# Transformer stack: gated first block, then MLA and MoBA layers with FFNs

A Trainium2 kernel in Tile, and a series of changes to it. Each change is traced through the code, then its result is given.

The kernel runs a first block with a gated side input, then two layers of attention (`mla`, then `moba`) and `ffn`, on 256 tokens held as two blocks of 128. Weights are loaded into "raw" slots (six) and split into high and low parts in `wh` and `wl` slots (four each), and three matmuls per product accumulate in PSUM tiles of tag "A" (four banks), "M" (three) or "V" (one). `modulation` queues 12 vectors in the order 1, 0, 2, 4, 3, 5 per layer, each as four units and a `fin`; `bg` and `units` take them from the queue between the main steps, `fetch` loads units ahead, and `bg_to` forces a vector to be complete. `halves` multiplies block 0, then block 1, calls `done(0)` between them and leaves `done(1)` as `pending` until a `flush`. Tile orders all engines from the reads and writes of each tile and hands out the slots of one tag in code order.

## The inputs

The reference program's inputs, by name, type and shape:

~~~text
x: float32 [1, 256, 1024]
p: float32 [1, 1, 256, 256]
w_in: float32 [1, 1024, 6736]
b_gate: float32 [1, 8]
conv_w: float32 [1, 4, 1024]
w_out: float32 [1, 1536, 1024]
norm_in: float32 [1, 1024]
m_norm: float32 [1, 1024]
rel_bias: float32 [32, 8]
w_ple: float32 [1, 256, 1024]
w_ple_gate: float32 [1, 1024, 1024]
norm_final: float32 [1024]
c_2: float32 [1, 1024]
positions_2: int32 [1, 256]
mod_w_2: float32 [2, 1024, 6144]
mod_b_2: float32 [2, 6144]
ln_g_2: float32 [2, 2, 1024]
ln_b_2: float32 [2, 2, 1024]
ffn_w_in_2: float32 [2, 1024, 5632]
ffn_conv_w_2: float32 [2, 3, 2816]
ffn_conv_b_2: float32 [2, 2816]
ffn_w_out_2: float32 [2, 2816, 1024]
mla_w_in_2: float32 [1, 1024, 576]
mla_q_norm_2: float32 [1, 256]
mla_w_uq_2: float32 [1, 256, 1536]
mla_kv_norm_2: float32 [1, 256]
mla_w_ukv_2: float32 [1, 256, 2048]
mla_w_o_2: float32 [1, 1024, 1024]
moba_w_in_2: float32 [1, 1024, 3072]
moba_w_o_2: float32 [1, 1024, 1024]
nsa_w_in_2: float32 [0, 1024, 2584]
nsa_cmp_pos_2: float32 [0, 2, 32, 128]
nsa_cmp_w1_2: float32 [0, 2, 4096, 128]
nsa_cmp_w2_2: float32 [0, 2, 128, 128]
nsa_w_o_2: float32 [0, 1024, 1024]
sb_w_in_2: float32 [0, 1024, 3072]
sb_w_o_2: float32 [0, 1024, 1024]
~~~

## The kernel

This version passes the check below. Parts that the changes do not touch are left out, as marked.

~~~python
import math
from contextlib import ExitStack, nullcontext
import numpy as np
import concourse.bass as bass
import concourse.tile as tile
from concourse import mybir
F32 = mybir.dt.float32
F32R = mybir.dt.float32r
I32 = mybir.dt.int32
AF = mybir.ActivationFunctionType
ALU = mybir.AluOpType
AX = mybir.AxisListType
PSUM = bass.MemoryType.PSUM
DRAM = bass.MemoryType.DRAM
P = 128
S = 256
D = 1024
KD = D // P
F = 2816
NF = F // P
BIG = 1.0e30
EPS = 1e-6
LN_EPS = 1e-5
ALPHA = 4.0 ** 0.25
N512 = (slice(0, 512), slice(512, 1024))
TAIL = (slice(0, 512), slice(512, 768), slice(768, 1024))
WARM = 15
LATE = 3
NW, NR = 4, 6
PS_BUFS = {"A": 4, "M": 3, "V": 1}
def blk(ap):
    return ap.rearrange("p (b c) -> p b c", b=2)
def rev(ap):
    return blk(ap)[:, :, ::-1]
class G:
    def __init__(self, ctx, tc, a):
        self.tc, self.nc, self.a = tc, tc.nc, a
        pool = lambda n, **kw: ctx.enter_context(tc.tile_pool(name=n, bufs=1, **kw))
        self.cp = pool("cp")
        self.sp = pool("stream")
        self.rp = pool("res")
        self.pp = pool("pp", space=PSUM)
        self.dp = pool("dp", space=DRAM)
        self.modrow = {}
        self.pending, self.marks, self.fed = None, [], {}
        self.queue, self.early, self.have = [], [], set()
        self.ahead = None
    def ps(self, name, tag):
        return self.pp.tile([P, 512], F32, tag=tag, bufs=PS_BUFS[tag], name="ps_" + name)
    def t1(self, name, dt=F32):
        return self.wk.tile([P, S], dt, tag="t1", bufs=18, name=name)
    def t3(self, name, dt=F32):
        return self.wk.tile([P, 3 * P], dt, tag="t3", bufs=8, name=name)
    def b2(self, name, dt=F32):
        return self.wk.tile([P, 512], dt, tag="b2", bufs=8, name=name)
    def b4(self, name):
        return self.wk.tile([P, D], F32, tag="b4", bufs=2, name=name)
    def col(self, n, name):
        return self.rp.tile([P, n], F32, tag=f"col{n}", bufs=16, name=name)
    def xt(self, name):
        return self.rp.tile([P, D], F32, tag="xt", bufs=2, name=name)
    def b4r(self, name):
        return self.wk.tile([P, D], F32, tag="row", bufs=3, name=name)
    def row(self, src, name):
        t = self.b4r("row_" + name)
        self.nc.sync.dma_start(t, src.to_broadcast([P, D]))
        return t
    def quad(self, name, dt=F32R):
        t = self.rp.tile([P, 4, S], dt, tag="xq", bufs=8, name=name)
        return [t[:, k, :] for k in range(4)]
    def xs(self, name):
        h, l = (sum((self.quad(f"{name}{p}{i}") for i in range(2)), []) for p in "hl")
        return list(zip(h, l))
    def bg(self, n=1, tensor=True):
        while self.queue and (n or self.queue[0][1] is None):
            load, mm, add, fin = self.queue.pop(0)
            if mm is None:
                fin()
                continue
            (mm if tensor else add)(self.early.pop(0) if self.early else load())
            n -= 1
    def fetch(self, n):
        while n and self.queue and self.queue[0][1] is None:
            self.queue.pop(0)[3]()
        units = [q for q in self.queue if q[1] is not None]
        for load, *_ in units[len(self.early):n]:
            self.early.append(load())
    def units(self, n):
        for _ in range(n):
            if self.queue and self.queue[0][1] is not None:
                load, mm, *_ = self.queue.pop(0)
                mm(self.early.pop(0) if self.early else load())
    def bg_to(self, i, m):
        while (i, m) not in self.have:
            self.bg()
    def flush(self):
        todo, self.pending = self.pending, None
        if todo is not None:
            todo()
    def after_marks(self, ctx):
        for ins in self.marks:
            ctx.enter_context(self.tc.issue_after(ins.ins))
    def raw(self, name):
        return self.sp.tile([P, 2 * D], F32, tag="raw", bufs=NR, name="raw_" + name)
    def wload(self, w, k0, nk, c0, n, name):
        raw = self.raw(name)
        rv = raw[:, 0:nk * n].rearrange("p (k c) -> p k c", k=nk)
        self.nc.sync.dma_start(rv, w[k0 * P:(k0 + nk) * P, c0:c0 + n].rearrange("(k p) c -> p k c", p=P))
        return rv
    def split(self, src, name, spare=False):
        shape = src.shape[1:]
        n = int(np.prod(shape))
        if spare:
            t = self.sp.tile([P, 2 * D], F32R, tag="raw", bufs=NR, name="ws_" + name)
            hv, lv = t[:, 0:n], t[:, D:D + n]
        else:
            h, l = (self.sp.tile([P, D], F32R, tag=t, bufs=NW, name=f"{t}_{name}") for t in ("wh", "wl"))
            hv, lv = h[:, 0:n], l[:, 0:n]
        if len(shape) == 2:
            hv, lv = (t.rearrange("p (a b) -> p a b", a=shape[0]) for t in (hv, lv))
        self.nc.scalar.copy(hv, src)
        self.nc.vector.tensor_tensor(lv, src, hv.bitcast(F32), op=ALU.subtract)
        return hv, lv
    def hilo(self, src, name, to=None):
        h, l = to or (self.t1(name + "h", F32R), self.t1(name + "l", F32R))
        self.nc.scalar.copy(h, src)
        self.last = self.nc.vector.tensor_tensor(l, src, h.bitcast(F32), op=ALU.subtract)
        return h, l
    def mm3(self, ps, wh, wl, xh, xl, start, stop, chk=False):
        T = self.nc.tensor
        T.matmul(ps, wh, xh, start=start, stop=False, skip_group_check=chk)
        T.matmul(ps, wh, xl, start=False, stop=False, skip_group_check=chk)
        T.matmul(ps, wl, xh, start=False, stop=stop, skip_group_check=chk)
    def mm3t(self, ps, xh, xl, wh, wl, start, stop):
        T = self.nc.tensor
        T.matmul(ps, xh, wh, start=start, stop=False)
        T.matmul(ps, xh, wl, start=False, stop=False)
        return T.matmul(ps, xl, wh, start=False, stop=stop)
    def proj(self, w, c0, n, x, name, tag="M", korder=None):
        K = len(x)
# ... lines 141 to 143 left out
        for c in range(0, n, per):
            rv = self.wload(w, 0, K, c0 + c * P, per * P, f"{name}{c}")
            for j in range(per):
                ps = self.ps(f"{name}{c + j}", tag)
                for kk in parts:
                    wh, wl = self.split(rv[:, kk[0]:kk[0] + len(kk), j * P:(j + 1) * P], f"{name}{c + j}_{kk[0]}")
                    for i, k in enumerate(kk):
                        self.mm3(ps[:, 0:S], wh[:, i], wl[:, i], *x[k], k == ks[0], k == ks[-1])
                yield c + j, ps[:, 0:S]
    def proj_tok(self, w, c0, n, x, out, name, tick):
        K = len(x)
        for c in range(0, n, 512):
            pst = [self.ps(f"{name}{c}_{tb}", "M") for tb in range(2)]
            for k4 in range(0, K, 4):
                rv = self.wload(w, k4, 4, c0 + c, 512, f"{name}{c}_{k4}")
                for k2 in range(0, 4, 2):
                    wh, wl = self.split(rv[:, k2:k2 + 2, :], f"{name}{c}_{k4}_{k2}")
                    for kk in range(2):
                        k = k4 + k2 + kk
                        for tb in range(2):
                            t = slice(tb * P, (tb + 1) * P)
                            self.mm3t(pst[tb], x[k][0][:, t], x[k][1][:, t], wh[:, kk], wl[:, kk], k == 0, k == K - 1)
                    tick()
            for tb in range(2):
                self.nc.scalar.copy(out[tb][:, c:c + 512], pst[tb])
    def halves(self, load, ks, x, acc, width, name, ends, done=None, fill=0, by_column=False, pre=None):
        ws = {}
        for i, k in enumerate(ks):
            with ExitStack() as ctx:
                if k != ends[0]:
                    self.after_marks(ctx)
                ws[k] = self.split(load(k), f"{name}{k}", i >= NW)
        if pre is not None:
            pre()
        self.fetch(fill)
        orders = []
        for tb in range(2):
            cols = list(enumerate(width[tb]))
            late = ks if by_column and tb else ks[-2:]
            orders.append([(k, n, c) for k in ks[:-len(late)] for n, c in cols] + [(k, n, c) for n, c in cols for k in late])
        ins = self.turned = None
        for tb in range(2):
            t = slice(tb * P, (tb + 1) * P)
            first = ins
            for i, (k, n, c) in enumerate(orders[tb]):
                with ExitStack() as ctx:
                    if first is not None and done is not None:
                        ctx.enter_context(self.tc.issue_after(first.ins))
                        if self.turned is not None and not by_column and i >= len(orders[tb]) - LATE:
                            ctx.enter_context(self.tc.issue_after(self.turned.ins))
                    wh, wl = ws[k]
                    ins = self.mm3t(acc(tb, n), x[k][0][:, t], x[k][1][:, t], wh[:, c], wl[:, c], k == ends[0], k == ends[1])
            if tb == 0:
                self.flush()
            if done is not None and tb == 0:
                done(0)
        if fill:
            with self.tc.issue_after(ins.ins):
                self.units(fill)
        if done is not None:
            self.pending = lambda: done(1)
    def tokens(self, w, x, groups, acc, done, name, c0=0, width=None, fill=0, by_column=False, pre=None, load=None):
        width = (N512, TAIL) if by_column else (width or N512,) * 2
        load = load or self.loader(w, c0, width[0][-1].stop, name)
        for ks in groups:
            end = (done, fill, by_column, pre) if ks is groups[-1] else ()
            self.halves(load, ks, x, acc, width, name, (groups[0][0], groups[-1][-1]), *end)
    def loader(self, w, c0, n, name):
        got = {}
        def load(k):
            if k not in got:
                k0 = k - k % 2
                rv = self.wload(w, k0, 2, c0, n, f"{name}{k0}")
                got[k0], got[k0 + 1] = rv[:, 0, :], rv[:, 1, :]
            return got[k]
        return load
    def pair(self, name, tag="A", third="M"):
        got = {}
        def acc(tb, n, w=512):
            if (tb, n) not in got:
                got[tb, n] = self.ps(f"{name}{tb}{n}", tag if n < 2 else third)
            return got[tb, n][:, 0:w]
        return acc
    def rsqrt(self, v, name, gain=1.0):
        n = v.shape[-1]
        y = self.col(n, name + "y")
        if gain != 1.0:
            self.nc.vector.tensor_scalar(y, v, 1.0 / (gain * gain), None, op0=ALU.mult)
            v = y
        self.nc.gpsimd.tensor_tensor(y, v, self.mhalf[:, 0:n], op=ALU.pow)
        return y
    def softmax(self, lg, pr, ps, mb, scale, name):
        V = self.nc.vector
# ... lines 237 to 242 left out
    def colsum(self, ps, q, src, c, start, stop):
        self.nc.tensor.matmul(ps[32 * q:32 * q + 32, c:c + S], self.ones[:, 0:32], src, start=start, stop=stop,
                              skip_group_check=True, tile_position=(0, 32 * q))
# ... lines 246 to 254 left out
    def feed(self, src, tbs, ks, scale, shift, x, name):
        A, V = self.nc.scalar, self.nc.vector
        n = P * len(tbs)
        per = 512 // n
        for i, k in enumerate(ks):
            if i % per == 0:
                ps = self.ps(f"{name}{tbs[0]}{k}", "M")
                for j in range(per):
                    for e, tb in enumerate(tbs):
                        kk = ks[i + j] * P
                        self.turned = self.nc.tensor.transpose(ps[:, j * n + e * P:j * n + (e + 1) * P], src[tb][:, kk:kk + P], self.ident)
            t = slice(tbs[0] * P, tbs[0] * P + n)
            tt = self.wk.tile([P, S], F32, tag="ft", bufs=2, name=f"{name}f{tbs[0]}{k}")[:, 0:n]
            h = x[k][0][:, t]
            v = ps[:, (i % per) * n:(i % per + 1) * n]
            ia = A.activation(h, v, AF.Identity, bias=shift[:, k:k + 1], scale=scale[:, k:k + 1])
            if len(tbs) == 1 and k % 2:
                V.tensor_scalar(tt, v, scale[:, k:k + 1], shift[:, k:k + 1], op0=ALU.mult, op1=ALU.add)
            else:
                A.activation(tt, v, AF.Identity, bias=shift[:, k:k + 1], scale=scale[:, k:k + 1])
            self.fed[k] = ia, V.tensor_tensor(x[k][1][:, t], tt, h.bitcast(F32), op=ALU.subtract)
    def mask(self, name, fill, base, cm, step, cmp=ALU.is_ge, pool=None):
        t = (pool or self.cp).tile([P, P], F32, tag=name, name=name)
        self.nc.gpsimd.memset(t, 0.0)
        self.nc.gpsimd.affine_select(t, t, [[step, P]], cmp, fill, base=base, channel_multiplier=cm)
        return t
    def rows(self, parts, name, queue=None):
        t = self.wk.tile([P, P], F32, tag="rows", bufs=3, name="rows" + name)
        n = 0
        for r in parts:
            (queue or self.nc.sync).dma_start(t[n:n + r.shape[0], :], r)
            n += r.shape[0]
        return t, n
    def columns(self, rows, name, tag):
        nc, (t, n) = self.nc, rows
        ps = self.ps("cols" + name, tag)
        nc.tensor.transpose(ps[:, 0:n], t[0:n, :], self.ident[0:n, 0:n])
        c = self.cp.tile([P, n], F32, tag="cols" + name, name="cols" + name)
        nc.vector.tensor_copy(c, ps[:, 0:n])
        return c
def vec(ap, s):
    return ap.rearrange(s, p=P)
def setup_first(g):
    nc, a = g.nc, g.a
    g.ident = g.mask("ident", 1.0, 0, 1, -1, cmp=ALU.not_equal)
    g.mhalf = g.cp.tile([P, 8], F32, tag="mhalf", name="mhalf")
    nc.gpsimd.memset(g.mhalf, -0.5)
    g.ones = g.cp.tile([P, P], F32, tag="ones", name="ones")
    nc.gpsimd.memset(g.ones, 1.0)
def setup_block1(g):
# ... lines 305 to 311 left out
    g.gbias = wk.tile([16, 1], F32, tag="gbias", name="gbias")
# ... lines 313 to 317 left out
    rb = wk.tile([32, 8], F32, tag="rb", name="rb")
# ... lines 319 to 324 left out
    scr = g.dp.tile([8, 384], F32, tag="relscr", name="relscr")
# ... lines 326 to 331 left out
def setup_block2(g):
    nc, a, cp = g.nc, g.a, g.cp
    V, A = nc.vector, nc.scalar
# ... lines 335 to 348 left out
    g.c = cp.tile([P, KD], F32, tag="c", name="c")
    V.scalar_tensor_tensor(g.c, th, 1.0, cc, op0=ALU.add, op1=ALU.mult)
def rope_tables(g):
    nc, a, cp = g.nc, g.a, g.cp
    V, A, G_ = nc.vector, nc.scalar, nc.gpsimd
# ... lines 354 to 357 left out
    invf = cp.tile([P, 1], F32, tag="invf", name="invf")
# ... lines 359 to 365 left out
    for name, turn, add in (("cos", 0.25, math.pi / 2), ("sin", 0.0, 0.0)):
# ... lines 367 to 377 left out
        t = cp.tile([P, S], F32, tag=name, name=name)
        A.activation(t, r, AF.Sin)
        g.trig.append(t)
    g.perm = cp.tile([P, P], F32, tag="perm", name="perm")
# ... lines 382 to 385 left out
    g.cm2 = cp.tile([P, S], F32, tag="cm2", name="cm2")
    G_.memset(g.cm2, 0.0)
    G_.affine_select(g.cm2[:, P:S], g.cm2[:, P:S], [[-1, P]], ALU.is_ge, -BIG, base=0, channel_multiplier=1)
    poc = cp.tile([P, 2], I32, tag="poc", name="poc")
    with nc.allow_non_contiguous_dma("one column of positions"):
        nc.sync.dma_start(poc, a["positions_2"][0].rearrange("(b p) -> p b", p=P))
    pocf = cp.tile([P, 2], F32, tag="pocf", name="pocf")
    g.tc.keep_in_program_order(V.tensor_copy(pocf, poc))
    g.dist = []
    for tb in range(2):
        n = (tb + 1) * P
        d = cp.tile([P, n], F32, tag=f"dist{tb}", name=f"dist{tb}")
# ... lines 398 to 403 left out
def block1(g):
    nc, a = g.nc, g.a
    V, A, T, G_ = nc.vector, nc.scalar, nc.tensor, nc.gpsimd
# ... lines 407 to 410 left out
    with g.tc.manual_schedule():
# ... lines 412 to 417 left out
        def parts_w(k, n, e):
            c, o = k // 2, slice(512 * (k % 2), 512 * (k % 2 + n))
            if k % 2 == 0 and e == 0:
                ws.append([g.sp.tile([P, D], F32R, tag=t, bufs=NW, name=f"{t}_ixq{c}") for t in ("wh", "wl")])
# ... lines 422 to 450 left out
        def trans(k, tb):
            o = (k % 2) * S + tb * P
            T.transpose(pst[k // 2][:, o:o + P], xs[tb][:, k * P:(k + 1) * P], g.ident)
# ... lines 454 to 501 left out
    def side():
# ... lines 503 to 523 left out
        mscr = g.dp.tile([4, S], F32, tag="mscr", name="mscr")
# ... lines 525 to 550 left out
        gcol = g.wk.tile([P, 2, 8], F32, tag="gcol", name="gcol")
        V.tensor_copy(gcol, ps[:, 0:16].rearrange("p (b c) -> p b c", b=2))
        en = g.wk.tile([P, 2, 4], F32, tag="en", name="en")
# ... lines 554 to 658 left out
        den, var = (g.wk.tile([P, 2, 4], F32, tag=n, name=n) for n in ("den", "mvar"))
# ... lines 660 to 681 left out
    iw = g.wk.tile([P, 2, 8], F32, tag="iw", name="iw")
    steps = side()
    n_tick = [0]
    def tick():
        next(steps, None)
        n_tick[0] += 1
        if n_tick[0] >= 16 and n_tick[0] % 2 == 0 and (0, 2) not in g.have:
            g.bg(tensor=n_tick[0] < 24)
# ... lines 690 to 742 left out
    for k in range(2):
        for tb in range(2):
            T.transpose(ps[:, k * S + tb * P:k * S + (tb + 1) * P], pin[:, tb, k * P:(k + 1) * P], g.ident)
    pT = [g.hilo(ps[:, k * S:(k + 1) * S], f"pT{k}") for k in range(2)]
    pw = [g.b4(f"pw{tb}") for tb in range(2)]
    pacc = g.pair("pw", "M")
    def pdone(tb):
        for n, c in enumerate(N512):
            A.copy(pw[tb][:, c], pacc(tb, n))
    g.tokens(a["w_ple"][0], pT, [[0, 1]], pacc, pdone, "pw")
    g.flush()
    rope_tables(g)
    hl = g.xs("hl")
    wacc = g.pair("wo")
    def hdone(tb):
        for n, c in enumerate(N512):
            V.tensor_tensor(xt[tb][:, c], xt[tb][:, c], wacc(tb, n), op=ALU.add)
        pst = g.transposed(xt[tb], f"hT{tb}")
        t = slice(tb * P, (tb + 1) * P)
        for k in range(KD):
            o = pst[k // 4][:, (k % 4) * P:(k % 4 + 1) * P]
            A.copy(hl[k][0][:, t], o)
            V.tensor_tensor(hl[k][1][:, t], o, hl[k][0][:, t].bitcast(F32), op=ALU.subtract)
    g.tokens(a["w_out"][0], mix, [[8, 9], [10, 11], [0, 1], [2, 3], [4, 5, 6, 7]], wacc, hdone, "wo")
    return xt, hl, pw
def gated(g, xt, hl, pw):
    nc, a = g.nc, g.a
    V, A = nc.vector, nc.scalar
    gacc = g.pair("pg")
    out = Norm(g, "fn")
    nf = g.row(a["norm_final"].rearrange("(o d) -> o d", o=1), "nf")
    g.bg_to(0, 0)
    aff = affine(g, "af0", g.norm_final, None, g.mod[0][1], g.mod[0][0])
    def done(tb):
        h, ss = xt[tb], g.col(2, f"fss{tb}")
        for n, c in enumerate(N512):
            th = g.b2(f"pgt{tb}{n}")
            A.activation(th, gacc(tb, n), AF.Tanh, scale=0.5)
            V.scalar_tensor_tensor(th, th, 1.0, pw[tb][:, c], op0=ALU.add, op1=ALU.mult)
            V.scalar_tensor_tensor(h[:, c], th, 0.5, h[:, c], op0=ALU.mult, op1=ALU.add)
            ia = A.activation(th, h[:, c], AF.Square, accum_out=ss[:, n:n + 1])
        v = g.col(1, f"fnv{tb}")
        V.tensor_scalar(v, ss[:, 0:1], ss[:, 1:2], D * EPS, op0=ALU.add, op1=ALU.add)
        r = g.rsqrt(v, f"fnr{tb}", 32.0)
        iv = V.tensor_scalar(h[:, 0:512], h[:, 0:512], r, None, op0=ALU.mult)
        if tb == 0:
            g.marks = [ia, iv]
        A.mul(h[:, 512:1024], h[:, 512:1024], r)
        out.emit(g, h, tb, aff)
    g.tokens(a["w_ple_gate"][0], hl, [[0, 1], [2, 3, 4, 5, 6, 7]], gacc, done, "pg", fill=2)
    out.rows = nf, None
    return out
def modulation(g):
    nc, a = g.nc, g.a
    V, T = nc.vector, nc.tensor
    g.mod = [[None] * 6, [None] * 6]
    for i in range(2):
        for m in (1, 0, 2, 4, 3, 5):
            def load(k, i=i, m=m):
                return g.wload(a["mod_w_2"][i], k, 2, D * m, D, f"mod{i}{m}{k}")
            st = {"ps": None, "acc": None, "tensor": 0}
            def quads(st, lhs, v, stop, i=i, m=m):
                start = st["ps"] is None
                if start:
                    st["ps"] = g.ps(f"mod{i}{m}", "V")[:, 0:S]
                for j in range(4):
                    T.matmul(st["ps"][32 * j:32 * j + 32, :], lhs, v[:, S * j:S * j + S], start=start, stop=stop,
                             skip_group_check=True, tile_position=(0, 32 * j))
            def mm(rv, k, st=st, quads=quads):
                for e in range(2):
                    st["tensor"] += 1
                    quads(st, g.c[:, k + e:k + e + 1].to_broadcast([P, 32]), rv[:, e], st["tensor"] == KD)
            def add(rv, k, st=st, i=i, m=m):
                for e in range(2):
                    c = g.c[:, k + e:k + e + 1]
                    if st["acc"] is None:
                        st["acc"] = g.rp.tile([P, D], F32, tag="modacc", bufs=1, name=f"modacc{i}{m}")
                        nc.scalar.mul(st["acc"], rv[:, e], c)
                    else:
                        nc.vector.scalar_tensor_tensor(st["acc"], rv[:, e], c, st["acc"], op0=ALU.mult, op1=ALU.add)
            def fin(i=i, m=m, st=st, quads=quads):
                if st["acc"] is not None:
                    quads(st, g.ones[:, 0:32], st["acc"], True)
                t, mb = (g.rp.tile([P, S], F32, tag=n, name=f"{n}{i}{m}") for n in ("modr", "modb"))
                src = g.a["mod_b_2"]
                nc.sync.dma_start(mb, bass.AP(src.tensor, src.offset + (6 * i + m) * D, [[S, 4], [0, 32], [1, S]]))
                with ExitStack() as ctx:
                    g.after_marks(ctx)
                    V.scalar_tensor_tensor(t, st["ps"], 0.5, mb, op0=ALU.mult, op1=ALU.add)
                pt = g.ps(f"modt{i}{m}", "V")
                for b in range(2):
                    T.transpose(pt[:, b * P:(b + 1) * P], t[:, b * P:(b + 1) * P], g.ident)
                c = g.cp.tile([P, KD], F32, tag=f"mod{i}{m}", name=f"mod{i}{m}")
                V.tensor_copy(c.rearrange("p (j b) -> p b j", b=2), pt[:, 0:S].rearrange("p (b j r) -> p b j r", b=2, j=4)[:, :, :, 0])
                g.mod[i][m] = c
                if m in (2, 5):
                    scr = g.dp.tile([1, D], F32, tag=f"modscr{i}{m}", name=f"modscr{i}{m}")
                    nc.sync.dma_start(scr.rearrange("o (j c) -> (o j) c", j=4), t.rearrange("(j r) c -> j r c", r=32)[:, 0, :])
                    g.modrow[i, m] = scr
                g.have.add((i, m))
            for k in range(0, KD, 2):
                g.queue.append((lambda k=k, f=load: f(k), lambda rv, k=k, f=mm: f(rv, k), lambda rv, k=k, f=add: f(rv, k), None))
            g.queue.append((None, None, None, fin))
def affine(g, name, gain, shift, scale, offset):
    V = g.nc.vector
    s1, b1 = g.col(8, name + "s"), g.col(8, name + "b")
    V.scalar_tensor_tensor(s1, scale, 1.0, gain, op0=ALU.add, op1=ALU.mult)
    if shift is None:
        V.tensor_copy(b1, offset)
    else:
        V.scalar_tensor_tensor(b1, scale, 1.0, shift, op0=ALU.add, op1=ALU.mult)
        V.tensor_tensor(b1, b1, offset, op=ALU.add)
    return s1, b1
class Norm:
    def __init__(self, g, name, joint=False):
        self.g, self.name, self.joint = g, name, joint
        self.x = g.xs(name)
        self.r = [None, None]
    def emit(self, g, xh, tb, aff):
        self.r[tb] = xh
        lo, hi = list(range(4)), list(range(4, KD))
        if self.joint:
            todo = [((0, 1), lo + hi)] if tb else []
        else:
            todo = [((1,), lo), ((0,), hi), ((1,), hi)] if tb else [((0,), lo)]
        for tbs, ks in todo:
            g.feed(self.r, tbs, ks, *aff, self.x, self.name)
    def residual(self):
        def step(t, row, op):
            def run(ins):
                with self.g.tc.issue_after(ins.ins):
                    self.g.nc.vector.tensor_tensor(t, t, row, op=op)
            return run
        gain, shift = self.rows
        todo = []
        for tb in range(2):
            todo.append(step(self.r[tb], gain, ALU.mult))
            if shift is not None:
                todo.append(step(self.r[tb], shift, ALU.add))
        return todo
def residual_moments(g, name, z, acc, cols, scale, after):
    V = g.nc.vector
    st, mv = g.col(18, f"{name}st"), g.col(2, f"{name}mv")
    with ExitStack() as ctx:
        for ins in after:
            ctx.enter_context(g.tc.issue_after(ins.ins))
        for n, c in enumerate(cols):
            t = g.b2(f"{name}t{n}")[:, 0:c.stop - c.start]
            V.tensor_tensor(t, acc(n), scale[:, c], op=ALU.mult)
            V.scalar_tensor_tensor(z[:, c], z[:, c], ALPHA, t, op0=ALU.mult, op1=ALU.add)
            V.bn_stats(st[:, 6 * n:6 * n + 6], z[:, c])
        V.bn_aggr(mv, st[:, 0:6 * len(cols)])
    return mv[:, 0:1], mv[:, 1:2]
def rstd(g, name, var):
    v = g.col(1, f"{name}v")
    g.nc.vector.tensor_scalar(v, var, LN_EPS, None, op0=ALU.add)
    return g.rsqrt(v, f"{name}r")
def resid_ln(g, i, j, prev, nxt, name):
    nc, a = g.nc, g.a
    V, A = nc.vector, nc.scalar
    scale = g.row(g.modrow[i, (2, 5)[j]], name + "m")
    gain, shift = (g.row(a[n][i, j:j + 1, :], name + n) for n in ("ln_g_2", "ln_b_2"))
    out = Norm(g, name, j == 0)
    aff = affine(g, name + "a", g.ln_g[:, i, j, :], g.ln_b[:, i, j, :], *nxt)
    def done(tb, acc):
        z, h = prev[tb], f"{name}{tb}"
        cols = TAIL if tb and out.joint else N512
        after = g.marks if tb and not out.joint else ()
        mean, var = residual_moments(g, h, z, lambda n: acc(tb, n), cols, scale, after)
        r = rstd(g, h, var)
        nr = g.col(1, f"{h}nr")
        iv = V.scalar_tensor_tensor(nr, mean, -1.0, r, op0=ALU.mult, op1=ALU.mult)
        V.tensor_scalar(z[:, 0:512], z[:, 0:512], mean, r, op0=ALU.subtract, op1=ALU.mult)
        A.activation(z[:, 512:1024], z[:, 512:1024], AF.Identity, bias=nr, scale=r)
        if out.joint == bool(tb):
            g.marks = [iv]
        out.emit(g, z, tb, aff)
    out.rows = gain, shift
    return out, done
def last_ln(g, prev):
    nc, a = g.nc, g.a
    V, A = nc.vector, nc.scalar
    scale = g.row(g.modrow[1, 5], "endm")
    gain, shift = (g.row(a[n][1, 1:2, :], "end" + n) for n in ("ln_g_2", "ln_b_2"))
    marks = []
    def done(tb, acc):
        z, h = prev[tb], f"end{tb}"
        cols = TAIL if tb else N512
        mean, var = residual_moments(g, h, z, lambda n: acc(tb, n), cols, scale, marks)
        r = rstd(g, h, var)
        if tb:
            for c in cols:
                V.scalar_tensor_tensor(z[:, c], z[:, c], mean, gain[:, c], op0=ALU.subtract, op1=ALU.mult)
        else:
            nr = g.col(1, f"{h}nr")
            marks.append(V.scalar_tensor_tensor(nr, mean, -1.0, r, op0=ALU.mult, op1=ALU.mult))
        for c in cols:
            o = z[:, c]
            if tb:
                V.scalar_tensor_tensor(o, o, r, shift[:, c], op0=ALU.mult, op1=ALU.add)
            else:
                A.activation(o, o, AF.Identity, bias=nr, scale=r)
                nc.gpsimd.tensor_tensor(o, o, gain[:, c], op=ALU.mult)
                nc.gpsimd.tensor_tensor(o, o, shift[:, c], op=ALU.add)
            (nc.sync if tb else nc.scalar).dma_start(g.out[0, tb * P:(tb + 1) * P, c], o)
    return done
def heads(g, name, logits, bias, scale, vtok, tag, fill, n=8):
    T, A = g.nc.tensor, g.nc.scalar
# ... lines 951 to 977 left out
def mla(g, x, ln, early):
    nc, a = g.nc, g.a
    V, A, T = nc.vector, nc.scalar, nc.tensor
# ... lines 981 to 984 left out
    kx = g.t1("krx")
    def done(tb):
        pk, pq = lacc(tb, 1, 320), lacc(tb, 0, 256)
        ss = g.col(2, f"lss{tb}")
        junk = g.b2(f"lsq{tb}")
        A.activation(junk[:, 0:S], pk[:, 0:S], AF.Square, accum_out=ss[:, 0:1])
        ia = A.activation(junk[:, S:2 * S], pq, AF.Square, accum_out=ss[:, 1:2])
        V.tensor_scalar(ss, ss, 256.0 * EPS, None, op0=ALU.add)
        r = g.rsqrt(ss, f"lr{tb}", 16.0)
        lt = g.b4(f"lt{tb}")[:, 0:640]
        V.tensor_scalar(lt[:, 0:S], pk[:, 0:S], r[:, 0:1], None, op0=ALU.mult)
        iv = V.tensor_scalar(lt[:, S:2 * S], pq, r[:, 1:2], 192.0 ** -0.5, op0=ALU.mult, op1=ALU.mult)
        if tb == 0:
            g.marks = [ia, iv]
        for e in range(2):
            A.copy(lt[:, 512 + 64 * e:576 + 64 * e], pk[:, S:320])
        p1, p2 = g.ps(f"ltT{tb}", "M"), g.ps(f"ltR{tb}", "M")
        t = slice(tb * P, (tb + 1) * P)
        for e in range(5):
            T.transpose((p1[:, e * P:(e + 1) * P] if e < 4 else p2[:, 0:P]), lt[:, e * P:(e + 1) * P], g.ident)
        for e, (h_, l_) in enumerate(ck + cq):
            w_ = g.lat_norm[:, (2 + e) % 4:(2 + e) % 4 + 1]
            o = p1[:, e * P:(e + 1) * P]
            A.mul(h_[:, t], o, w_)
            V.scalar_tensor_tensor(l_[:, t], o, w_, h_[:, t].bitcast(F32), op0=ALU.mult, op1=ALU.subtract)
        A.copy(kx[:, t], p2[:, 0:P])
# ... lines 1011 to 1040 left out
    def units(hf):
        rv, raw = first.pop() if first else loads(hf)
        with ExitStack() as ctx:
            if hf == 0:
                g.after_marks(ctx)
            ws = [g.split(rv[:, k, :], f"ukv{hf}{k}") for k in range(2)]
        wv = [[t.rearrange("p (h c) -> p h c", h=4) for t in w_] for w_ in ws]
        pv = [g.ps(f"mlv{hf}{tb}", "M") for tb in range(2)]
        for tb in range(2):
            for k in range(2):
                t = slice(tb * P, (tb + 1) * P)
                o = pv[tb].rearrange("p (h c) -> p h c", h=4)
                g.mm3t(o, ck[k][0][:, t], ck[k][1][:, t], wv[k][0][:, :, P:S], wv[k][1][:, :, P:S], k == 0, k == 1)
            A.copy(vt[tb][:, 512 * hf:512 * hf + 512], pv[tb])
            yield
        for hh in range(4):
            h = 4 * hf + hh
            ps = g.ps(f"kn{h}", "M")
            for k in range(2):
                g.mm3(ps[:, 0:S], wv[k][0][:, hh, 0:P], wv[k][1][:, hh, 0:P], *ck[k], k == 0, k == 1)
            A.copy(kn[h], ps[:, 0:S])
            yield
        with ExitStack() as ctx:
            if hf == 0:
                g.after_marks(ctx)
            wq = [g.split(raw[:, k, :], f"uq{hf}{k}") for k in range(2)]
        for pr in range(2):
            ps = g.ps(f"qr{hf}{pr}", "M")
            for k in range(2):
                h_, l_ = (t[:, 512 + P * pr:512 + P * pr + P] for t in wq[k])
                g.mm3(ps[:, 0:S], h_, l_, *cq[k], k == 0, k == 1)
            xq = g.t1(f"qrx{hf}{pr}")
            V.tensor_copy(xq, ps[:, 0:S])
            yield
            qr[2 * hf + pr] = rope(xq, f"qr{hf}{pr}")
            for e in range(2):
                hh = 2 * pr + e
                h = 4 * hf + hh
                ps = g.ps(f"qn{h}", "M")
                for k in range(2):
                    h_, l_ = (t[:, hh * P:hh * P + P] for t in wq[k])
                    g.mm3(ps[:, 0:S], h_, l_, *cq[k], k == 0, k == 1)
                ins = V.tensor_copy(qn[h], ps[:, 0:S])
                if hf and rest:
                    rest.pop(0)(ins)
                yield
    for _ in units(0):
        pass
    later = units(1)
    def fill(st):
        for _ in range(4):
            next(later, None)
        if (0, 3) not in g.have:
            g.bg()
    def logits(h, out, tb):
        n = (tb + 1) * P
        T.matmul(out, qn[h][:, tb * P:n], kn[h][:, 0:n], start=True, stop=False)
        T.matmul(out, qr[h // 2][:, tb * P:n], kr[h % 2][:, 0:n], start=False, stop=True)
    o = heads(g, "mla", logits, (g.cm2[:, P:S], g.cm2), lambda h: 1.0, vt, "M", fill)
    n, done = ln()
    acc = g.pair("mlay")
    part = lambda tb, n: acc(tb, n, (N512, TAIL)[tb][n].stop - (N512, TAIL)[tb][n].start)
    g.tokens(a["mla_w_o_2"][0], o, [[0, 1], [2, 3], [4, 5, 6, 7]], part, lambda tb: done(tb, part), "mlay", fill=4, by_column=True)
    return n
def moba(g, x, ln, early):
    nc, a = g.nc, g.a
    A, T, V = nc.scalar, nc.tensor, nc.vector
    w = a["moba_w_in_2"][0]
    vacc = g.pair("mobav")
    load = g.ahead or g.loader(w, 2048, D, "mobav")
    vt = [g.b4(f"mobav{tb}") for tb in range(2)]
    def vdone(tb):
        for n, c in enumerate(N512):
            A.copy(vt[tb][:, c], vacc(tb, n))
    g.tokens(w, x, [[0, 1, 2, 3], [4, 5], [6, 7]], vacc, vdone, "mobav", c0=2048, load=load)
    g.flush()
    rest = early()
    q, k = [], []
    def units():
        for hp in range(4):
            for m, ps in g.proj(w, 256 * hp, 2, x, f"mobaq{hp}"):
                q.append(g.t1(f"mobaq{2 * hp + m}"))
                A.mul(q[-1], ps, 128.0 ** -0.5 * 2.0 ** (2 * hp + m + 1))
                yield
            for m, ps in g.proj(w, 1024 + 256 * hp, 2, x, f"mobak{hp}"):
                k.append(g.t1(f"mobak{2 * hp + m}"))
                A.copy(k[-1], ps)
                yield
    proj = units()
    for _ in range(5):
        next(proj)
    def fill(st):
        for _ in range(2):
            next(proj, None)
        if st >= 1 and rest:
            rest.pop(0)(g.smr)
        if (1, 3) not in g.have:
            g.bg()
    def logits(h, out, tb):
        n = (tb + 1) * P
        T.matmul(out, q[h][:, tb * P:n], k[h][:, 0:n], start=True, stop=True)
    o = heads(g, "moba", logits, g.dist, lambda h: 2.0 ** -(h + 1), vt, "V", fill)
    n, done = ln()
    acc = g.pair("mobay")
    part = lambda tb, n: acc(tb, n, (N512, TAIL)[tb][n].stop - (N512, TAIL)[tb][n].start)
    g.tokens(a["moba_w_o_2"][0], o, [[0, 1], [2, 3], [4, 5, 6, 7]], part, lambda tb: done(tb, part), "mobay", fill=4, by_column=True)
    return n
def ffn(g, i, x, ln, early):
    nc, a = g.nc, g.a
    V, A = nc.vector, nc.scalar
    w, wo = a["ffn_w_in_2"][i], a["ffn_w_out_2"][i]
    cw, cb = g.ffc[i], g.ffb[i]
    hid = [None] * NF
    def gate(n, pa):
        s = g.t1(f"fs{i}_{n}")
        A.activation(s, pa, AF.Identity, bias=cb[:, n:n + 1], scale=cw[:, 2, n:n + 1])
        V.scalar_tensor_tensor(s[:, 1:S], pa[:, 0:S - 1], cw[:, 1, n:n + 1], s[:, 1:S], op0=ALU.mult, op1=ALU.add)
        V.scalar_tensor_tensor(s[:, 2:S], pa[:, 0:S - 2], cw[:, 0, n:n + 1], s[:, 2:S], op0=ALU.mult, op1=ALU.add)
        A.activation(s, s, AF.Gelu_apprx_tanh)
        return s
    def hidden(n, e, pb):
        V.tensor_tensor(e, e, pb, op=ALU.mult)
        hid[n] = g.hilo(e, f"fo{i}_{n}", hid[n])
    g.flush()
    acc = [g.ps(f"fi{i}{n}", "A") for n in range(4)]
    for k2 in range(0, KD, 2):
        rv = g.raw(f"fi{i}_{k2}").rearrange("p (k e c) -> p k e c", k=2, e=2)
        for e in range(2):
            nc.sync.dma_start(rv[:, :, e, :], w[k2 * P:(k2 + 2) * P, e * F:e * F + 512].rearrange("(k p) c -> p k c", p=P))
        for j in range(2):
            k = k2 + j
            with ExitStack() as ctx:
                if True:
                    g.after_marks(ctx)
                if k >= 1:
                    for ins in g.fed[k - 1]:
                        ctx.enter_context(g.tc.issue_after(ins.ins))
                wh, wl = g.split(rv[:, j].rearrange("p e c -> p (e c)"), f"fi{i}_{k}")
            for n in range(4):
                for e in range(2):
                    c = slice(512 * e + n * P, 512 * e + (n + 1) * P)
                    g.mm3(acc[n][:, e * S:(e + 1) * S], wh[:, c], wl[:, c], *x[k], k == 0 and e == 0, k == KD - 1, chk=True)
    hid[0:8] = g.xs(f"fh{i}")
    hid[8:12] = [[g.t3(f"fh{i}{n}{p}", F32R)[:, 0:S] for p in "hl"] for n in range(4)]
    hid[12:15] = [[t[:, 0:S], t[:, S:2 * S]] for t in (g.b2(f"fh{i}{n}", F32R) for n in range(3))]
    for n in range(4):
        hidden(n, gate(n, acc[n][:, 0:S]), acc[n][:, S:2 * S])
    rest = early()
    todo = [0, 2]
    last = NF - (6, 8)[i]
    acc = g.pair(f"fy{i}", third="V")
    width = N512, TAIL if i else N512
    part = lambda tb, n: acc(tb, n, width[tb][n].stop - width[tb][n].start)
    load = g.loader(wo, 0, D, f"fo{i}_")
    ends = 0, NF - 1
    for c in range(4, NF, 2):
        ra = g.wload(w, 0, KD, c * P, 2 * P, f"fa{i}_{c}")
        rb = g.wload(w, 0, KD, F + c * P, 2 * P, f"fb{i}_{c}")
        gs = []
        for e, rv in enumerate((ra, rb)):
            ps = g.ps(f"f{i}{e}_{c}", "M")
            for j in range(2):
                wh, wl = g.split(rv[:, :, j * P:(j + 1) * P], f"f{i}{e}_{c + j}")
                for k in range(KD):
                    g.mm3(ps[:, j * S:(j + 1) * S], wh[:, k], wl[:, k], *x[k], k == 0, k == KD - 1)
            for j in range(2):
                o = ps[:, j * S:(j + 1) * S]
                hidden(c + j, gs[j], o) if e else gs.append(gate(c + j, o))
        todo.append(c)
        if c >= 6 and rest:
            rest.pop(0)(g.last)
        g.bg(2 if i == 0 and c < 16 else 1, tensor=False)
        if c == NF - 4:
            n, done = ln()
        while todo[0] < min(c, last):
            m = todo[0]
            ks = [k for k in (m, m + 1) if k < last]
            g.halves(load, ks, hid, part, width, f"fo{i}_", ends)
            todo = todo[1:]
    def pre():
        if i == 0:
            g.ahead = g.loader(a["moba_w_in_2"][0], 2048, D, "mobav")
            g.ahead(0), g.ahead(2)
    g.halves(load, list(range(last, NF)), hid, part, width, f"fo{i}_", ends, lambda tb: done(tb, part), 0 if i else 3, i == 1, pre)
    return n
def program(tc, a, out):
    with ExitStack() as ctx:
        g = G(ctx, tc, a)
        g.out = out
        g.wk = ctx.enter_context(tc.tile_pool(name="wk", bufs=1))
        h, hl, pw = block1(g)
        n = gated(g, h, hl, pw)
        for i in range(2):
            def mid(i=i, n=n):
                g.bg_to(i, 3)
                return resid_ln(g, i, 0, n.r, (g.mod[i][4], g.mod[i][3]), f"ln{i}0")
            n = (mla, moba)[i](g, n.x, mid, n.residual)
            def end(i=i, n=n):
                g.bg_to(i, 5)
                if i == 0:
                    g.bg_to(1, 0)
                    return resid_ln(g, 0, 1, n.r, (g.mod[1][1], g.mod[1][0]), "ln01")
                return None, last_ln(g, n.r)
            n = ffn(g, i, n.x, end, n.residual)
        g.flush()
_INS = ["x", "p", "w_in", "b_gate", "conv_w", "w_out", "norm_in", "m_norm", "rel_bias", "w_ple", "w_ple_gate", "norm_final",
# ... lines 1247 to 1249 left out
def constants():
# ... lines 1251 to 1255 left out
    return {"buckets": (np.arange(32)[:, None] == b[None, :]).astype(np.float32),
            "inv_freq": np.tile(f, 4).reshape(P, 1).astype(np.float32)}
def kernel(**inputs):
# ... lines 1259 to 1263 left out
    a = {n[3:-5]: nc.dram_tensor(n, v.shape, mybir.dt.from_np(v.dtype), kind="ExternalInput").ap() for n, v in arrays.items()}
    out = nc.dram_tensor("out_0_dram", (1, S, D), F32, kind="ExternalOutput").ap()
# ... lines 1266 to 1270 left out
~~~

## The check

Each version is built for the chip and then run in the instruction-level simulator with its race detector on. The run must end, and the outputs must be finite and agree with the reference within bounds. A version can fail by a data race (a PSUM bank conflict among them), a semaphore race, a deadlock, NaN or inf, wrong values, a read of memory that it has not written, or a refusal by the build. The simulator fills memory that was never written with NaN and refuses most reads of bytes that still belong to an earlier tile. Tile gives a tile its slot at its first write; tiles of one tag take their slots in the order in which the code first writes them, while other ready work may be reordered; a deadlock over slots is found when the kernel is built.

## Change 1, to the kernel above

~~~diff
--- before.py
+++ after.py
@@ -166,13 +166,13 @@
                     tick()
             for tb in range(2):
                 self.nc.scalar.copy(out[tb][:, c:c + 512], pst[tb])
-    def halves(self, load, ks, x, acc, width, name, ends, done=None, fill=0, by_column=False, pre=None):
+    def halves(self, load, ks, x, acc, width, name, ends, done=None, fill=0, by_column=False, pre=None, spare=0):
         ws = {}
         for i, k in enumerate(ks):
             with ExitStack() as ctx:
                 if k != ends[0]:
                     self.after_marks(ctx)
-                ws[k] = self.split(load(k), f"{name}{k}", i >= NW)
+                ws[k] = self.split(load(k), f"{name}{k}", i < spare or i >= NW)
         if pre is not None:
             pre()
         self.fetch(fill)
@@ -202,12 +202,15 @@
                 self.units(fill)
         if done is not None:
             self.pending = lambda: done(1)
-    def tokens(self, w, x, groups, acc, done, name, c0=0, width=None, fill=0, by_column=False, pre=None, load=None):
+    def tokens(self, w, x, groups, acc, done, name, c0=0, width=None, fill=0, by_column=False, pre=None, load=None, spare=0, each=None):
         width = (N512, TAIL) if by_column else (width or N512,) * 2
         load = load or self.loader(w, c0, width[0][-1].stop, name)
         for ks in groups:
-            end = (done, fill, by_column, pre) if ks is groups[-1] else ()
+            end = (done, fill, by_column, pre) if ks is groups[-1] else (None, 0, False, None, spare)
             self.halves(load, ks, x, acc, width, name, (groups[0][0], groups[-1][-1]), *end)
+            spare = 0
+            if each is not None and ks is not groups[-1]:
+                each()
     def loader(self, w, c0, n, name):
         got = {}
         def load(k):
@@ -763,7 +766,8 @@
             o = pst[k // 4][:, (k % 4) * P:(k % 4 + 1) * P]
             A.copy(hl[k][0][:, t], o)
             V.tensor_tensor(hl[k][1][:, t], o, hl[k][0][:, t].bitcast(F32), op=ALU.subtract)
-    g.tokens(a["w_out"][0], mix, [[8, 9], [10, 11], [0, 1], [2, 3], [4, 5, 6, 7]], wacc, hdone, "wo")
+    g.tokens(a["w_out"][0], mix, [[8, 9], [10, 11], [0, 1], [2, 3], [4, 5, 6, 7]], wacc, hdone, "wo",
+             each=lambda: g.bg(tensor=False))
     return xt, hl, pw
 def gated(g, xt, hl, pw):
     nc, a = g.nc, g.a
@@ -789,7 +793,7 @@
             g.marks = [ia, iv]
         A.mul(h[:, 512:1024], h[:, 512:1024], r)
         out.emit(g, h, tb, aff)
-    g.tokens(a["w_ple_gate"][0], hl, [[0, 1], [2, 3, 4, 5, 6, 7]], gacc, done, "pg", fill=2)
+    g.tokens(a["w_ple_gate"][0], hl, [[0, 1], [2, 3, 4, 5, 6, 7]], gacc, done, "pg")
     out.rows = nf, None
     return out
 def modulation(g):
@@ -854,17 +858,14 @@
         V.tensor_tensor(b1, b1, offset, op=ALU.add)
     return s1, b1
 class Norm:
-    def __init__(self, g, name, joint=False):
-        self.g, self.name, self.joint = g, name, joint
+    def __init__(self, g, name):
+        self.g, self.name = g, name
         self.x = g.xs(name)
         self.r = [None, None]
     def emit(self, g, xh, tb, aff):
         self.r[tb] = xh
         lo, hi = list(range(4)), list(range(4, KD))
-        if self.joint:
-            todo = [((0, 1), lo + hi)] if tb else []
-        else:
-            todo = [((1,), lo), ((0,), hi), ((1,), hi)] if tb else [((0,), lo)]
+        todo = [((1,), lo), ((0,), hi), ((1,), hi)] if tb else [((0,), lo)]
         for tbs, ks in todo:
             g.feed(self.r, tbs, ks, *aff, self.x, self.name)
     def residual(self):
@@ -902,19 +903,19 @@
     V, A = nc.vector, nc.scalar
     scale = g.row(g.modrow[i, (2, 5)[j]], name + "m")
     gain, shift = (g.row(a[n][i, j:j + 1, :], name + n) for n in ("ln_g_2", "ln_b_2"))
-    out = Norm(g, name, j == 0)
+    out = Norm(g, name)
     aff = affine(g, name + "a", g.ln_g[:, i, j, :], g.ln_b[:, i, j, :], *nxt)
     def done(tb, acc):
         z, h = prev[tb], f"{name}{tb}"
-        cols = TAIL if tb and out.joint else N512
-        after = g.marks if tb and not out.joint else ()
+        cols = TAIL if tb and j == 0 else N512
+        after = g.marks if tb else ()
         mean, var = residual_moments(g, h, z, lambda n: acc(tb, n), cols, scale, after)
         r = rstd(g, h, var)
         nr = g.col(1, f"{h}nr")
         iv = V.scalar_tensor_tensor(nr, mean, -1.0, r, op0=ALU.mult, op1=ALU.mult)
         V.tensor_scalar(z[:, 0:512], z[:, 0:512], mean, r, op0=ALU.subtract, op1=ALU.mult)
         A.activation(z[:, 512:1024], z[:, 512:1024], AF.Identity, bias=nr, scale=r)
-        if out.joint == bool(tb):
+        if tb == 0:
             g.marks = [iv]
         out.emit(g, z, tb, aff)
     out.rows = gain, shift
@@ -1091,7 +1092,7 @@
         for _ in range(4):
             next(later, None)
         if (0, 3) not in g.have:
-            g.bg()
+            g.bg(0 if g.queue[0][1] is None else 1)
     def logits(h, out, tb):
         n = (tb + 1) * P
         T.matmul(out, qn[h][:, tb * P:n], kn[h][:, 0:n], start=True, stop=False)
@@ -1100,7 +1101,7 @@
     n, done = ln()
     acc = g.pair("mlay")
     part = lambda tb, n: acc(tb, n, (N512, TAIL)[tb][n].stop - (N512, TAIL)[tb][n].start)
-    g.tokens(a["mla_w_o_2"][0], o, [[0, 1], [2, 3], [4, 5, 6, 7]], part, lambda tb: done(tb, part), "mlay", fill=4, by_column=True)
+    g.tokens(a["mla_w_o_2"][0], o, [[0, 1], [2, 3], [4, 5, 6, 7]], part, lambda tb: done(tb, part), "mlay", by_column=True)
     return n
 def moba(g, x, ln, early):
     nc, a = g.nc, g.a
@@ -1134,8 +1135,8 @@
             next(proj, None)
         if st >= 1 and rest:
             rest.pop(0)(g.smr)
-        if (1, 3) not in g.have:
-            g.bg()
+        if st and (1, 3) not in g.have:
+            g.bg(0 if g.queue[0][1] is None else 1, tensor=False)
     def logits(h, out, tb):
         n = (tb + 1) * P
         T.matmul(out, q[h][:, tb * P:n], k[h][:, 0:n], start=True, stop=True)
@@ -1147,7 +1148,7 @@
     return n
 def ffn(g, i, x, ln, early):
     nc, a = g.nc, g.a
-    V, A = nc.vector, nc.scalar
+    V, A, T = nc.vector, nc.scalar, nc.tensor
     w, wo = a["ffn_w_in_2"][i], a["ffn_w_out_2"][i]
     cw, cb = g.ffc[i], g.ffb[i]
     hid = [None] * NF
~~~

The change drops the joint form of `Norm`, adds `spare` to `halves` and `spare` and `each` to `tokens`, and moves modulation units between `w_out`, `gated`, `mla` and `moba`. Two things are to be checked: whether every "V" bank that `quads` opens is read by `fin` without waiting on a later "V" tile, and whether every `x[k]` that `ffn` multiplies has been fed for both token blocks.

`mid` runs `g.bg_to(0, 3)` and the `fill` of `mla` stops at that vector, so 20 units are used when `ffn` starts. Its loop takes two at six values of `c` and one at three, which makes 35. The closing `self.units(fill)` takes unit 35 by `mm`, opens `mod12` and stops at the pending `fin`. In `moba`, `if st and (1, 3) not in g.have` runs that `fin` with `g.bg(0 ...)`. It closes the bank with `quads(st, g.ones[:, 0:32], st["acc"], True)` and reads it into `t` before it asks for `pt`. That read needs no new "V" slot, so "V" tiles of `heads` written later in the code wait for it, and not it for them. `mobay` takes units 44 to 47; their `fin` runs at `c` of 4, ahead of the first `fy1` write.

`emit` feeds block 0 of `lo` in `done(0)`, and `((1,), lo), ((0,), hi), ((1,), hi)` in `done(1)`. The first is traced inside `mlay`. `ffn` calls `g.flush()` before its first `g.mm3`, which traces the second. All eight `x[k]` hold both blocks when they are read.

Verdict: it passes the check.

Result: the version passed the check.

## Change 2, on top of change 1

~~~diff
--- before.py
+++ after.py
@@ -1162,30 +1162,31 @@
     def hidden(n, e, pb):
         V.tensor_tensor(e, e, pb, op=ALU.mult)
         hid[n] = g.hilo(e, f"fo{i}_{n}", hid[n])
+    facc = g.pair(f"fi{i}")
+    ft = [g.b4(f"fi{i}t{tb}") for tb in range(2)]
+    got = {}
+    def fload(k):
+        k2 = k - k % 2
+        if k2 not in got:
+            got[k2] = g.raw(f"fi{i}_{k2}").rearrange("p (k e c) -> p k e c", k=2, e=2)
+            for e in range(2):
+                nc.sync.dma_start(got[k2][:, :, e, :], w[k2 * P:(k2 + 2) * P, e * F:e * F + 512].rearrange("(k p) c -> p k c", p=P))
+        return got[k2][:, k % 2].rearrange("p e c -> p (e c)")
+    def fdone(tb):
+        for n, c in enumerate(N512):
+            A.copy(ft[tb][:, c], facc(tb, n))
+    g.tokens(None, x, [[0, 1, 2, 3], [4, 5, 6, 7]], facc, fdone, f"fi{i}_", load=fload, spare=2)
     g.flush()
-    acc = [g.ps(f"fi{i}{n}", "A") for n in range(4)]
-    for k2 in range(0, KD, 2):
-        rv = g.raw(f"fi{i}_{k2}").rearrange("p (k e c) -> p k e c", k=2, e=2)
-        for e in range(2):
-            nc.sync.dma_start(rv[:, :, e, :], w[k2 * P:(k2 + 2) * P, e * F:e * F + 512].rearrange("(k p) c -> p k c", p=P))
-        for j in range(2):
-            k = k2 + j
-            with ExitStack() as ctx:
-                if True:
-                    g.after_marks(ctx)
-                if k >= 1:
-                    for ins in g.fed[k - 1]:
-                        ctx.enter_context(g.tc.issue_after(ins.ins))
-                wh, wl = g.split(rv[:, j].rearrange("p e c -> p (e c)"), f"fi{i}_{k}")
-            for n in range(4):
-                for e in range(2):
-                    c = slice(512 * e + n * P, 512 * e + (n + 1) * P)
-                    g.mm3(acc[n][:, e * S:(e + 1) * S], wh[:, c], wl[:, c], *x[k], k == 0 and e == 0, k == KD - 1, chk=True)
     hid[0:8] = g.xs(f"fh{i}")
     hid[8:12] = [[g.t3(f"fh{i}{n}{p}", F32R)[:, 0:S] for p in "hl"] for n in range(4)]
     hid[12:15] = [[t[:, 0:S], t[:, S:2 * S]] for t in (g.b2(f"fh{i}{n}", F32R) for n in range(3))]
     for n in range(4):
-        hidden(n, gate(n, acc[n][:, 0:S]), acc[n][:, S:2 * S])
+        ps = g.ps(f"fit{i}{n}", "A")
+        for e in range(2):
+            for tb in range(2):
+                c = 512 * e + n * P
+                T.transpose(ps[:, e * S + tb * P:e * S + (tb + 1) * P], ft[tb][:, c:c + P], g.ident)
+        hidden(n, gate(n, ps[:, 0:S]), ps[:, S:2 * S])
     rest = early()
     todo = [0, 2]
     last = NF - (6, 8)[i]
@@ -1210,7 +1211,7 @@
         todo.append(c)
         if c >= 6 and rest:
             rest.pop(0)(g.last)
-        g.bg(2 if i == 0 and c < 16 else 1, tensor=False)
+        g.bg(1 if i else 2, tensor=False)
         if c == NF - 4:
             n, done = ln()
         while todo[0] < min(c, last):
@@ -1222,7 +1223,7 @@
         if i == 0:
             g.ahead = g.loader(a["moba_w_in_2"][0], 2048, D, "mobav")
             g.ahead(0), g.ahead(2)
-    g.halves(load, list(range(last, NF)), hid, part, width, f"fo{i}_", ends, lambda tb: done(tb, part), 0 if i else 3, i == 1, pre)
+    g.halves(load, list(range(last, NF)), hid, part, width, f"fo{i}_", ends, lambda tb: done(tb, part), 0 if i else 2, i == 1, pre)
     return n
 def program(tc, a, out):
     with ExitStack() as ctx:
~~~

The change computes the first four FFN column blocks token-major through `g.tokens`, transposes them back, and has the first `ffn` take two background units at every `c` and two in its closing fill. Two things are to be checked: whether the `flush` inside `halves` fills each slice of `x` before a matmul reads it, and whether the "A" banks of `facc` and the "raw" slots of the spare splits come free without a circular wait.

The first `fi` group is k 0 to 3. For `tb` 0 it reads block 0 of `x[0]` to `x[3]`, which `emit` fed in `done(0)` of the attention output. `self.flush()` follows and traces `done(1)`, which feeds `((1,), lo), ((0,), hi), ((1,), hi)`. Block 1 of this group and all of k 4 to 7 come after it, so every slice is written before its matmul.

"A" has four banks. The two `facc` tiles of `tb` 0 take banks that `done(0)` reads; the two of `tb` 1 are first written after the flush, whose `residual_moments` reads the other two and needs nothing of `fi`. `fdone` copies all four out before the four `fit` tiles are written.

`fi` writes six "raw" tiles: four loads, freed by their splits, and two spare splits, freed by the matmuls of k 0 and 1, which wait only for these splits, `x` and those banks. The queue goes from 20 by nine times two to 38, and by the closing fill to 40. `moba` brings it to 44, so `mobay` takes units 44 to 47 ahead of `fy1`.

Verdict: it passes the check.

Result: the version passed the check.

## Change 3, on top of change 2

~~~diff
--- before.py
+++ after.py
@@ -1101,7 +1101,7 @@
     n, done = ln()
     acc = g.pair("mlay")
     part = lambda tb, n: acc(tb, n, (N512, TAIL)[tb][n].stop - (N512, TAIL)[tb][n].start)
-    g.tokens(a["mla_w_o_2"][0], o, [[0, 1], [2, 3], [4, 5, 6, 7]], part, lambda tb: done(tb, part), "mlay", by_column=True)
+    g.tokens(a["mla_w_o_2"][0], o, [[0, 1], [2, 3], [4, 5, 6, 7]], part, lambda tb: done(tb, part), "mlay", fill=4, by_column=True)
     return n
 def moba(g, x, ln, early):
     nc, a = g.nc, g.a
~~~

The change gives the `mlay` call of `g.tokens` `fill=4`, so four modulation units run on the tensor engine after its matmuls. Two things are to be checked: whether the four `early` loads and the `fi` loads with their spare splits share the "raw" slots without a cycle, and whether the shifted queue still releases each "V" bank before `heads` or `fy1` needs it.

In the last `mlay` group `self.fetch(fill)` writes four "raw" tiles after that group's splits are traced. The weight tiles ahead of them are freed by those splits, which need only `wh` and `wl` slots. `self.units(fill)` reads the four tiles with matmuls placed after the last `mlay` matmul, and these need the "V" bank, which the `fin` of vector (0, 3) has finished with. The six "raw" tiles of `fi` come next in slot order and, where no other slot is free, wait for those matmuls. Nothing in `mlay` or `units` reads an `fi` tile, so the waits run one way.

The queue stands at 20 after `g.bg_to(0, 3)` and at 24 after the fill, with `mod05` stopped at `st["tensor"] == KD`. `fi`, `feed` and `fit` use "A" and "M", and `g.bg` at `c` of 4 pops the `fin` first. Nine times two units give 42. The closing fill takes 42 and 43 and opens `mod13`; its `fin` reads the bank without a new "V" slot, so `heads` can wait for it. At 44, `mobay` takes the last four, and their `fin` is traced at `c` of 4 before `fy1` is first written.

Verdict: it passes the check.

Result: the version passed the check.

## Change 4, on top of change 2

~~~diff
--- before.py
+++ after.py
@@ -1175,7 +1175,7 @@
     def fdone(tb):
         for n, c in enumerate(N512):
             A.copy(ft[tb][:, c], facc(tb, n))
-    g.tokens(None, x, [[0, 1, 2, 3], [4, 5, 6, 7]], facc, fdone, f"fi{i}_", load=fload, spare=2)
+    g.tokens(None, x, [[0, 1, 2, 3], [4, 5, 6, 7]], facc, fdone, f"fi{i}_", load=fload)
     g.flush()
     hid[0:8] = g.xs(f"fh{i}")
     hid[8:12] = [[g.t3(f"fh{i}{n}{p}", F32R)[:, 0:S] for p in "hl"] for n in range(4)]
~~~

The change drops `spare=2` from the `fi` call of `g.tokens`, so its first two splits take `wh` and `wl` slots instead of "raw" ones. Two things are to be checked: whether the four `wh` and `wl` slots held by the preceding `mlay` or `mobay` group are released independently of `fi`, and whether the second group's splits can wait for the first group's matmuls without a cycle.

`NW` is 4. The last group of `mlay` and of `mobay` is `[4, 5, 6, 7]`, so its four splits hold every `wh` and `wl` slot until their matmuls for both blocks are over. Those matmuls read `o` and write PSUM tiles that the group `[0, 1]` already opened. For `tb` 1 the only added edge is `issue_after(first.ins)`, and `first` is their own last matmul of `tb` 0. No `fi` tile is read, so the four slots come free and the splits of k 0 to 3 take them.

The second `fi` group then needs four slots that k 0 to 3 hold. The `tb` 0 matmuls of the first group need `x` from `done(0)` and two "A" banks that `done(0)` reads. The `tb` 1 matmuls need what `self.flush()` traces in between: `done(1)` reads the other two "A" banks and feeds `x` through "M" tiles, activations and vector subtractions, with no call of `split`. Hence the first group finishes without anything of k 4 to 7, and its slots pass on. Of `fi`, "raw" now carries only the four `fload` tiles, each freed by its splits.

Verdict: it passes the check.

Result: the version passed the check.

## Change 5, on top of change 2

~~~diff
--- before.py
+++ after.py
@@ -766,8 +766,7 @@
             o = pst[k // 4][:, (k % 4) * P:(k % 4 + 1) * P]
             A.copy(hl[k][0][:, t], o)
             V.tensor_tensor(hl[k][1][:, t], o, hl[k][0][:, t].bitcast(F32), op=ALU.subtract)
-    g.tokens(a["w_out"][0], mix, [[8, 9], [10, 11], [0, 1], [2, 3], [4, 5, 6, 7]], wacc, hdone, "wo",
-             each=lambda: g.bg(tensor=False))
+    g.tokens(a["w_out"][0], mix, [[8, 9], [10, 11], [0, 1], [2, 3], [4, 5, 6, 7]], wacc, hdone, "wo")
     return xt, hl, pw
 def gated(g, xt, hl, pw):
     nc, a = g.nc, g.a
@@ -793,7 +792,7 @@
             g.marks = [ia, iv]
         A.mul(h[:, 512:1024], h[:, 512:1024], r)
         out.emit(g, h, tb, aff)
-    g.tokens(a["w_ple_gate"][0], hl, [[0, 1], [2, 3, 4, 5, 6, 7]], gacc, done, "pg")
+    g.tokens(a["w_ple_gate"][0], hl, [[0, 1], [2, 3, 4, 5, 6, 7]], gacc, done, "pg", fill=2)
     out.rows = nf, None
     return out
 def modulation(g):
~~~

The change removes the `each` callback from the `w_out` call and gives the `w_ple_gate` call `fill=2`. Two things are to be checked: whether the "V" bank that `units` opens in `gated` is accumulated, stopped and read by `fin` before another "V" tile needs it, and whether `bg_to` still leaves the queue where the later `fill` counts need it.

`tick` takes units only while `(0, 2) not in g.have`, and `gated` calls `g.bg_to(0, 0)`, so the `w_ple_gate` fill starts at a point from 8 to 12 and ends at 14 or below. Where `st["ps"]` is None, `quads` opens the bank with four matmuls, one per 32-partition quadrant; the Trainium skill's page on PSUM says that a starting matmul clears the bits of its bank only on the quadrants it writes, so the four starts do not disturb one another. The remaining units of the vector add to that bank and ask for no other. It is stopped by `st["tensor"] == KD`, or by the `quads` call on `st["acc"]` in `fin`, and `fin` reads it into `t` before it writes `pt`. The queue is first in, first out, so the next modulation tile follows that read, and `mla` passes "M" to `heads`.

From 14 or less, the `fill` of `mla` and `g.bg_to(0, 3)` stop at exactly 20. `ffn` adds 18 and the closing fill two, which is 40. `moba` stops at 44, and `mobay` takes 44 to 47 before `fy1` opens "V".

Verdict: it passes the check.

Result: the version passed the check.

## Change 6, on top of change 2

~~~diff
--- before.py
+++ after.py
@@ -766,8 +766,7 @@
             o = pst[k // 4][:, (k % 4) * P:(k % 4 + 1) * P]
             A.copy(hl[k][0][:, t], o)
             V.tensor_tensor(hl[k][1][:, t], o, hl[k][0][:, t].bitcast(F32), op=ALU.subtract)
-    g.tokens(a["w_out"][0], mix, [[8, 9], [10, 11], [0, 1], [2, 3], [4, 5, 6, 7]], wacc, hdone, "wo",
-             each=lambda: g.bg(tensor=False))
+    g.tokens(a["w_out"][0], mix, [[8, 9], [10, 11], [0, 1], [2, 3], [4, 5, 6, 7]], wacc, hdone, "wo")
     return xt, hl, pw
 def gated(g, xt, hl, pw):
     nc, a = g.nc, g.a
@@ -1144,7 +1143,7 @@
     n, done = ln()
     acc = g.pair("mobay")
     part = lambda tb, n: acc(tb, n, (N512, TAIL)[tb][n].stop - (N512, TAIL)[tb][n].start)
-    g.tokens(a["moba_w_o_2"][0], o, [[0, 1], [2, 3], [4, 5, 6, 7]], part, lambda tb: done(tb, part), "mobay", fill=4, by_column=True)
+    g.tokens(a["moba_w_o_2"][0], o, [[0, 1], [2, 3], [4, 5, 6, 7]], part, lambda tb: done(tb, part), "mobay", by_column=True)
     return n
 def ffn(g, i, x, ln, early):
     nc, a = g.nc, g.a
~~~

The change removes the `each` callback from the `w_out` call and `fill=4` from the `mobay` call, leaving those modulation units to later calls. Two things are to be checked: whether the last modulation's `quads` can obtain the "V" bank without waiting on `fy1`, whose reader needs `modrow[1, 5]`, and whether `bg_to` completes every earlier vector before `affine` or `resid_ln` uses it.

`g.bg_to(1, 3)` and the guarded `fill` of `moba` leave 44 of 48 units used. `mobay` takes none now, so the four of (1, 5) go to `g.bg(1 if i else 2, tensor=False)` at `c` of 4, 6, 8 and 10. They are `add` units and open no bank; the first `quads` is in `fin` at `c` of 10. At `c` of 4, right after `g.bg`, the `while` loop already runs `halves` for m 0 and 2. With `TAIL` for `tb` 1, the third column tile of `fy1` goes to `third="V"` and takes the only slot. `mod15` comes behind it.

That slot is freed once `done(1)` of `last_ln` has run `V.tensor_tensor(t, acc(n), scale[:, c], op=ALU.mult)` on it. `scale` is `g.row(g.modrow[1, 5], "endm")`; that row is copied from the `t` of `fin`, and this `t` is computed from `mod15`, which waits for the slot. The holder waits for the waiter.

The other vectors are in order: `bg_to` reaches (0, 0), (0, 3), (0, 5), (1, 0) and (1, 3) before each use. The single "V" slot alone locks the build.

Verdict: it deadlocks.

Result: the version deadlocked.

~~~text
DeadlockException: Deadlock detected!
Tile ps_mod15_8717 (needed by I-8718, InstMatmult from kernel.py::812) is waiting for a slot of tag 'V' of pool 'pp' (bufs=1); all of that tag's slots are held by ps_fy112_8173.
If the tiles on a line above must be live at the same time, raise bufs= for their tag or give some of them another tag.
  line 1267, in kernel: with tile.TileContext(nc, schedule_with_timeline_sim=True) as tc:
~~~

## Change 7, on top of change 2

~~~diff
--- before.py
+++ after.py
@@ -804,11 +804,12 @@
         for m in (1, 0, 2, 4, 3, 5):
             def load(k, i=i, m=m):
                 return g.wload(a["mod_w_2"][i], k, 2, D * m, D, f"mod{i}{m}{k}")
+            tag = "M" if (i, m) == (1, 5) else "V"
             st = {"ps": None, "acc": None, "tensor": 0}
-            def quads(st, lhs, v, stop, i=i, m=m):
+            def quads(st, lhs, v, stop, i=i, m=m, tag=tag):
                 start = st["ps"] is None
                 if start:
-                    st["ps"] = g.ps(f"mod{i}{m}", "V")[:, 0:S]
+                    st["ps"] = g.ps(f"mod{i}{m}", tag)[:, 0:S]
                 for j in range(4):
                     T.matmul(st["ps"][32 * j:32 * j + 32, :], lhs, v[:, S * j:S * j + S], start=start, stop=stop,
                              skip_group_check=True, tile_position=(0, 32 * j))
@@ -858,8 +859,8 @@
         V.tensor_tensor(b1, b1, offset, op=ALU.add)
     return s1, b1
 class Norm:
-    def __init__(self, g, name):
-        self.g, self.name = g, name
+    def __init__(self, g, name, joint=False):
+        self.g, self.name, self.joint = g, name, joint
         self.x = g.xs(name)
         self.r = [None, None]
     def emit(self, g, xh, tb, aff):
@@ -1144,7 +1145,7 @@
     n, done = ln()
     acc = g.pair("mobay")
     part = lambda tb, n: acc(tb, n, (N512, TAIL)[tb][n].stop - (N512, TAIL)[tb][n].start)
-    g.tokens(a["moba_w_o_2"][0], o, [[0, 1], [2, 3], [4, 5, 6, 7]], part, lambda tb: done(tb, part), "mobay", fill=4, by_column=True)
+    g.tokens(a["moba_w_o_2"][0], o, [[0, 1], [2, 3], [4, 5, 6, 7]], part, lambda tb: done(tb, part), "mobay", by_column=True)
     return n
 def ffn(g, i, x, ln, early):
     nc, a = g.nc, g.a
~~~

The change puts the last modulation's accumulator under tag "M" while `pt` keeps "V", drops `fill=4` from `mobay`, and restores an unused `joint` argument. Two things are to be checked: whether nothing that must finish before `fy1` frees the "V" bank depends on `modt15`, and whether the "M" slots suffice when `quads` opens `mod15` among the `ffn` projections.

The units 44 to 47 are `add` units at `c` of 4, 6, 8 and 10 of `ffn` for layer 1, and `fin` runs at `c` of 10. The third column tile of `fy1` has held "V" since `c` of 4. `quads` opens the accumulator under "M", and `V.scalar_tensor_tensor` reads it into `t`, from which `modrow[1, 5]` is copied. `last_ln` takes only that row as `scale`, so its `done(1)` can read and free the `fy1` tile. `pt` of the same `fin` waits for "V" until then. Behind it are two transposes and the copy into `g.mod[1][5]`, which no printed line reads; `mid` and `end` use entries 4, 3, 1 and 0. No later tile asks for "V" or "modr", and other ready work may pass these instructions.

"M" has three banks. At `c` of 10 two projection tiles are traced first, freed by `gate` and `hidden` without the modulation, and the accumulator is the third. It needs `st["acc"]` and `g.ones` only and is freed by the read into `t`, so the projections of `c` 12 get their banks. `joint` is stored and never read.

Verdict: it passes the check.

Result: the version passed the check.
